# A change to a kernel

A Trainium2 kernel in raw Bass. Each change is traced through the code before it is run; then its result is given, and at the end why.

## The inputs

From the reference program:

~~~python
D_MODEL = 1024
BATCH = 1
SEQ = 1024
DEPTH = 2
GRID_W = 64
CTX_LEN = 256
N_MIXERS = 2
MIXER_MLA = 0
MIXER_CONV = 1
N_A = (DEPTH + 1) // 2
N_B = DEPTH // 2
MLA_HEADS = 8
Q_LORA = 384
KV_LORA = 128
NOPE_DIM = 128
ROPE_DIM = 64
V_DIM = 128
QK_DIM = NOPE_DIM + ROPE_DIM
ROPE_THETA = 10000.0
Q_BLOCK = 128
CONV_WIDTH = 31
FFN_DIM = 2816
FFN_CONV_WIDTH = 3
EPS = 1e-6
kernel_name = "hybrid_mla_conformer_dit_block"
_drawn_inputs = setup_inputs
def setup_inputs(seed: int = 0) -> dict:
    key = jax.random.key(seed)
    ks = iter(jax.random.split(key, 40))
    f32 = jnp.float32
    D = D_MODEL
    def nrm(shape, scale):
        return jax.random.normal(next(ks), shape, f32) * scale
    def gain(shape):
        return 1.0 + nrm(shape, 0.05)
    return {
        "x": nrm((BATCH, SEQ, D), 1.0),
        "c": nrm((BATCH, D), 1.0),
        "ctx": nrm((BATCH, CTX_LEN, D), 1.0),
        "c_ctx": nrm((D,), 1.0),
        "w_mod": nrm((DEPTH, D, 6 * D), 0.5 * D ** -0.5),
        "b_mod": nrm((DEPTH, 6 * D), 0.01),
        "g_pre_mix": gain((DEPTH, D)),
        "g_post_mix": gain((DEPTH, D)),
        "g_pre_ffn": gain((DEPTH, D)),
        "g_post_ffn": gain((DEPTH, D)),
        "mla_w_dqkv": nrm((N_A, D, Q_LORA + KV_LORA + ROPE_DIM), D ** -0.5),
        "mla_g_q": gain((N_A, Q_LORA)),
        "mla_w_uq": nrm((N_A, Q_LORA, MLA_HEADS * QK_DIM), Q_LORA ** -0.5),
        "mla_g_kv": gain((N_A, KV_LORA)),
        "mla_w_ukv": nrm((N_A, KV_LORA, MLA_HEADS * (NOPE_DIM + V_DIM)), KV_LORA ** -0.5),
        "mla_w_o": nrm((N_A, MLA_HEADS * V_DIM, D), (MLA_HEADS * V_DIM) ** -0.5),
        "cv_w_pw1": nrm((N_B, D, 2 * D), D ** -0.5),
        "cv_b_pw1": nrm((N_B, 2 * D), 0.01),
        "cv_w_dw": nrm((N_B, CONV_WIDTH, D), CONV_WIDTH ** -0.5),
        "cv_b_dw": nrm((N_B, D), 0.01),
        "cv_g_ln": gain((N_B, D)),
        "cv_b_ln": nrm((N_B, D), 0.01),
        "cv_w_pw2": nrm((N_B, D, D), D ** -0.5),
        "cv_b_pw2": nrm((N_B, D), 0.01),
        "ffn_w_up": nrm((DEPTH, D, 2 * FFN_DIM), D ** -0.5),
        "ffn_w_dw": nrm((DEPTH, FFN_CONV_WIDTH, 2 * FFN_DIM), FFN_CONV_WIDTH ** -0.5),
        "ffn_b_dw": nrm((DEPTH, 2 * FFN_DIM), 0.01),
        "ffn_w_down": nrm((DEPTH, FFN_DIM, D), FFN_DIM ** -0.5),
    }
def setup_inputs(seed=0):
    import zlib
    import numpy as np
    out = dict(_drawn_inputs(seed))
    spreads = {}
    factors = {'g_pre_mix': 3.317,
     'g_post_mix': 2.821,
     'g_post_ffn': 2.79,
     'mla_g_q': 8.0,
     'mla_g_kv': 3.296,
     'cv_b_pw1': 30.586,
     'cv_b_dw': 22.934,
     'cv_g_ln': 3.549,
     'cv_b_ln': 38.613,
     'cv_b_pw2': 28.891,
     'ffn_b_dw': 8.0}
    for name, (base, spread) in spreads.items():
        noise = np.random.default_rng([zlib.crc32(name.encode()), seed]).standard_normal(out[name].shape)
        drawn = base * np.exp(spread * noise) if base else spread * noise
        out[name] = jnp.asarray(drawn.astype(out[name].dtype))
    for name, factor in factors.items():
        out[name] = (out[name] * factor).astype(out[name].dtype)
    return out
~~~

## The kernel

This version passes the check below. Parts that the changes do not touch are left out, as marked.

~~~python
import math
from contextlib import ExitStack
import concourse.bass as bass
from concourse import mybir
P = 128
D = 1024
L = 1024
CTX = 256
KEYS = L + CTX
CB = D // P
HALF = 512
HEADS = 8
DN_START = 2
# ... lines 14 to 19 left out
FB = 22
GROUPS = FB // 2
# ... lines 22 to 24 left out
U_FFN = (22, 112)
U_PW1, U_PW2 = 88, 104
UNITS = 178
M_DQKV, M_WO, M_PW1, M_PW2 = 0, 6, 58, 74
M_FFN = (14, 82)
V_C, V_CCTX, V_BMOD = 0, 8, 16
V_PREMIX, V_POSTMIX, V_PREFFN, V_POSTFFN = 112, 128, 144, 160
V_GQ, V_GKV, V_BPW1, V_WDW, V_BDW, V_GLN, V_BLN, V_BPW2 = 176, 179, 180, 196, 444, 452, 460, 468
V_FW, V_FB = 476, 740
NV = 828
C_MOD, C_MODX, C_SC, C_EPS, C_MX, C_NM, C_RS, C_RI, C_GV, C_AV, C_AX, C_STD, C_RSTD = (
    0, 96, 112, 128, 129, 137, 145, 153, 161, 169, 177, 185, 195)
NC_SMALL = 205
MODS = 6 * CB
N_MOD, N_A, N_B, N_KV, N_Q = 0, 64, 80, 96, 106
PE_TAPS, PE_TAPS_LAST = 7, 12
F_A, F_T, F_SQ, F_ACC, F_RT, F_MD, F_RAW, F_ACCX, F_END = 0, 8192, 10240, 12288, 13312, 14592, 17664, 19712, 19968
R_H, R_W, R_G, R_END = 0, 16384, 24576, 33792
R_CQ, R_K0, R_V0, R_V1, R_K1, R_PT, R_CKV, R_KR, R_Q = 0, 6144, 8704, 11264, 13824, 20480, 24576, 27136, 29696
def slot_of(u):
    return u % 4 if u < U_HEAD else (u - U_HEAD) % 2 if u < U_WO else (u + 2) % 4
def prior(u):
    return u - 14 if u in (U_WO + 2, U_WO + 3) else u - 2 if U_HEAD <= u <= U_WO + 1 else u - 4
def freed(u):
# ... lines 49 to 57 left out
    at, m0, d0 = u - U_FFN[layer], M_FFN[layer], DN_START + CB * GROUPS * layer
# ... lines 59 to 64 left out
class Chain:
    def __init__(self, engine, sem):
        self.engine, self.sem, self.n, self.term = engine, sem, 0, 0
# ... lines 68 to 71 left out
    def lag(self, ins):
        ins.then_inc(self.sem, 1)
        self.n += 1
        self.engine.wait_ge(self.sem, self.n - 1)
# ... lines 76 to 80 left out
def build(nc, xT, ctxT, units, modw, vecs, ident_d, cs_d, cosd_d, sind_d, outT):
    F32, F32R = mybir.dt.float32, mybir.dt.float32r
    ALU, ACT, AX = mybir.AluOpType, mybir.ActivationFunctionType, mybir.AxisListType
    MUL, ADD, SUB = ALU.mult, ALU.add, ALU.subtract
    xs_d = nc.dram_tensor("residual", (CB, P, L), F32, kind="Internal").ap()
    os_d = nc.dram_tensor("heads_out", (HEADS, P, L), F32, kind="Internal").ap()
    with ExitStack() as ctx:
        F = ctx.enter_context(nc.sbuf_tensor("f32_region", [P, F_END], F32))
        with nc.sbuf_tensor("f32r_region", [P, R_END], F32R) as R:
            pass
        R32 = ctx.enter_context(nc.sbuf_tensor("f32r_region_plain", [P, R_END], F32))
        V = ctx.enter_context(nc.sbuf_tensor("vectors", [P, NV], F32))
        S = ctx.enter_context(nc.sbuf_tensor("small", [P, NC_SMALL], F32))
        ones = ctx.enter_context(nc.sbuf_tensor("ones", [P, P], F32))
        ident = ctx.enter_context(nc.sbuf_tensor("ident", [P, P], F32))
        PS = ctx.enter_context(nc.psum_tensor("psum", [P, 8 * HALF], F32))
        def sem(name):
            return ctx.enter_context(nc.semaphore(name))
        small_in, ctx_in, table_in = sem("small_in"), sem("ctx_in"), sem("table_in")
        x_in = [sem(f"x_in{s}") for s in range(CB // 2)]
        raw_in = [sem(f"raw_in{s}") for s in range(2)]
        w_hi, w_lo = sem("w_hi"), sem("w_lo")
        mm_done, mm_free = sem("mm_done"), sem("mm_free")
        const_set = sem("const_set")
        sq_ready, sq_used = sem("sq_ready"), sem("sq_used")
        acc_ready, sums_out, std_ready, diag_ready, rt_out = (
            sem("acc_ready"), sem("sums_out"), sem("std_ready"), sem("diag_ready"), sem("rt_out"))
        row_ready, cols_out = sem("row_ready"), sem("cols_out")
        silu_c = sem("silu_c")
        mod1_in = [[sem(f"mod1_in{v}_{j}") for j in range(CB // 2)] for v in range(2)]
        mod_in = [sem(f"mod_in{s}") for s in range(2)]
        mod_part, mod_used, mod_acc, mod_mm, mod_out = sem("mod_part"), sem("mod_used"), sem("mod_acc"), sem("mod_mm"), sem("mod_out")
        ht_ready, h_act, h_hi, h_lo = sem("ht_ready"), sem("h_act"), sem("h_hi"), sem("h_lo")
        latent_in, mmx_done, rope_k, lat_scaled, lat_hi, lat_lo = (
            sem("latent_in"), sem("mmx_done"), sem("rope_k"), sem("lat_scaled"), sem("lat_hi"), sem("lat_lo"))
        pj_done, pj_free, pj_t, pj_hi = sem("pj_done"), sem("pj_free"), sem("pj_t"), sem("pj_hi")
        s_done, s_max, s_free, p_ready = sem("s_done"), sem("s_max"), sem("s_free"), sem("p_ready")
        tp_done, tp_hi, tp_lo, pt_free, o_free = sem("tp_done"), sem("tp_hi"), sem("tp_lo"), sem("pt_free"), sem("o_free")
# ... lines 119 to 125 stand in the diff
        sig_ready, diag_in, start_in, taps_done, conv_done, conv_free = (
            sem("sig_ready"), sem("diag_in"), sem("start_in"), sem("taps_done"), sem("conv_done"), sem("conv_free"))
        dve_chain, act_chain, pool_chain = sem("dve_chain"), sem("act_chain"), sem("pool_chain")
        def f(at, n=L):
            return F[:, at:at + n]
        def r(at, n=L):
            return R[:, at:at + n]
        def A(k):
            return f(F_A + k * L)
# ... lines 135 to 140 stand in the diff
            return f(F_RAW + s * L)
        def w(slot, part, at=0, n=L):
            return r(R_W + slot * 2 * L + part * L + at, n)
        def sq(i):
            return f(F_SQ + (i % 2) * L)
        def pair(m):
            return PS[:, (m % 2) * 2 * HALF:(m % 2 + 1) * 2 * HALF]
        def bank(b, n=HALF, at=0):
# ... lines 149 to 155 stand in the diff
        def tap_diag(i, t):
            return f(F_MD + ((i % 2) * PE_TAPS_LAST + t) * P, P)
        def pe_taps(i):
            return PE_TAPS if i < CB - 1 else PE_TAPS_LAST
        def mod1(v, k, n=1):
            return R32[:, R_H + (v * CB + k) * L:R_H + (v * CB + k + n) * L]
        def shift_acc(s):
            return R32[:, 28672 + s * L:28672 + (s + 1) * L]
        def x_at(at, k):
            return R32[:, at + k * L:at + (k + 1) * L]
        def conv_out(i, half=None):
            b = 4 + 2 * (i % 2)
            return PS[:, b * HALF:(b + 2) * HALF] if half is None else bank(b + half)
        CS, ROPET, OST = f(F_SQ), [f(F_SQ + L + i * HALF, HALF) for i in range(2)], [f(F_ACC + i * HALF, HALF) for i in range(2)]
        U = [f(F_T, L + 2 * PAD), f(F_T + L + 2 * PAD, L + 2 * PAD)]
# ... lines 171 to 173 left out
        def G(g, jj, part, half=None):
            at = R_G + (g % 2) * 4 * L + jj * 2 * L + part * L
            return r(at) if half is None else r(at + half * HALF, HALF)
        def wait(engine, s, value):
            if not isinstance(value, int) or value > 0:
                engine.wait_ge(s, value)
        KP = [(0, HALF), (HALF, HALF), (2 * HALF, CTX)]
        PIECES = [("q", 0, HALF), ("qr", 0, HALF), ("k", *KP[0]), ("k", *KP[2]), ("k", *KP[1]),
# ... lines 182 to 215 left out
        def _(pool):
            chain = Chain(pool, pool_chain)
            pool.wait_ge(silu_c, 2)
            pool.wait_ge(mod_used, CB)
            for t in range(10):
                for k in range(2):
                    pool.dma_start(f(F_MD + k * L), modw[t + 2, k]).then_inc(mod_in[k], 16)
                for k in range(CB):
# ... lines 224 to 226 left out
                    if k == 0:
                        pool.wait_ge(mod_mm, t + 1)
                        chain(pool.tensor_scalar(acc, part, S[:, C_SC:C_SC + 1], 1.0, MUL, MUL))
                    else:
                        chain(pool.tensor_scalar(part, part, S[:, C_SC + 2 * k:C_SC + 2 * k + 1], 1.0, MUL, MUL))
                        add = pool.tensor_tensor(acc, acc, part, ADD)
                        if k < CB - 1:
                            chain(add)
                        else:
                            add.then_inc(mod_acc, 1)
                            pool.wait_ge(mod_acc, t + 1)
                    if k + 2 < CB:
# ... lines 239 to 245 stand in the diff
                return 16 * (u // 2 + 1)
            def split(u):
                if u >= UNITS:
                    return
                act.wait_ge(raw_in[u % 2], raw_count(u))
                if prior(u) >= 0:
                    by, count = freed(prior(u))
                    act.wait_ge({"mm": mm_done, "pj": pj_done, "dn": dn_done}[by], count)
                copy(w(slot_of(u), 0), raw(u % 2)).then_inc(w_hi, 1)
            def square(src, n=L):
                wait(act, sq_used, n_sq[0] - 1)
                out = f(F_SQ + (n_sq[0] % 2) * L, n)
                act.activation(out, src, ACT.Square).then_inc(sq_ready, 1)
                n_sq[0] += 1
            def std(at, width, n=CB, b=7, sums=None):
# ... lines 261 to 270 stand in the diff
                if func is not None:
                    act.activation(src, src, func, bias=shift).then_inc(h_act, 1)
                    n_act[0] += 1
                    act.wait_ge(h_act, n_act[0])
                    copy(dst, src).then_inc(h_hi, 1)
                else:
                    act.activation(dst, src, ACT.Identity, bias=shift).then_inc(h_hi, 1)
# ... lines 278 to 283 left out
            act.activation(S[:, C_SC:C_SC + 2 * CB:2], V[:, V_C:V_C + CB], ACT.Silu).then_inc(silu_c, 1)
            act.activation(S[:, C_SC + 1:C_SC + 2 * CB:2], V[:, V_CCTX:V_CCTX + CB], ACT.Silu).then_inc(silu_c, 1)
# ... lines 286 to 333 left out
            def piece_hi(head, par, i):
                kind, start, width = PIECES[i]
                if kind == "qr":
                    act.wait_ge(pj_t, 2 * head + (start // HALF + 1))
                    src = ROPET[start // HALF]
                else:
                    act.wait_ge(pj_done, 10 * head + (i + 1))
                    src = bank(6 + i % 2, width)
# ... lines 342 to 359 left out
            def out_copy(n, par, head):
                act.wait_ge(pt_free, NKB * n + (4 + NKB))
                half = par % 2
# ... lines 363 to 412 left out
            def y_blocks(u0, m0, bias, b, x_src):
                for n in range(CB):
                    split(u0 + n + 3)
                    act.wait_ge(mm_done, m0 + n + 1)
                    if n == 0:
                        fetch(b, x_src, R_G)
                    if bias is None:
                        copy(A(n), pair(n)).then_inc(mm_free, 1)
                    else:
                        act.activation(A(n), pair(n), ACT.Identity, bias=V[:, bias + n:bias + n + 1]).then_inc(mm_free, 1)
                    act.wait_ge(mm_free, m0 + n + 1)
                    square(A(n))
            def fetch(b, x_src, at):
                if b:
# ... lines 427 to 446 stand in the diff
                    u = u0 + c
                    act.wait_ge(raw_in[u % 2], 96 * i + raw_count(u))
                    by, count = freed(prior(u))
                    if by == "mm":
                        act.wait_ge(mm_done, 8 * i + count)
                    if by == "dn" or c < 8:
                        act.wait_ge(dn_done, 2 * CB * i + (count if by == "dn" else d0))
                    copy(w(slot_of(u), 0), raw(u % 2)).then_inc(w_hi, 1)
                def g_part(i, j, g):
                    if j % 2 == 0:
                        wait(act, dn_done, 2 * CB * i + (d0 + CB * (g - 1)))
                    act.wait_ge(gp_ready, 4 * i + (j0 + j + 1))
                    copy(G(g, j % 2, 0), f(F_T + L)).then_inc(g_hi, 1)
                def up(i, g, q):
                    m, j, val = m0 + 4 * g + q, 2 * g + q // 2, q % 2
                    mi, ji = 8 * i + m, 4 * i + j
                    act.wait_ge(mm_done, mi + 1)
                    col = ji + FB * val
# ... lines 465 to 470 left out
                    act.activation(f(F_T + val * L), pair(q), ACT.Identity, scale=V[:, bass.ds(wv + 2 * FB + col, 1)],
                                   bias=V[:, bass.ds(V_FB + layer * 2 * FB + col, 1)]).then_inc(tap_done, 1)
                    if not val:
# ... lines 474 to 476 left out
                        act.activation(f(F_T), f(F_T), ACT.Silu).then_inc(silu_g, 1)
# ... lines 478 to 490 left out
                fetch(b, xs_d, R_H)
                split(u0 + 66)
                split(u0 + 67)
                for c in range(CB):
                    act.wait_ge(dn_free, d0 + CB * (GROUPS - 1) + c + 1)
# ... lines 496 to 502 stand in the diff
                split(U_PW1 + 2 * i + 3)
                split(U_PW1 + 2 * i + 4)
                act.wait_ge(mm_done, M_PW1 + 2 * i + 2)
                act.activation(f(F_SQ + L), pair(1), ACT.Sigmoid,
                               bias=V[:, V_BPW1 + CB + i:V_BPW1 + CB + i + 1]).then_inc(sig_ready, 1)
                if i >= 2:
                    act.wait_ge(conv_done, i - 1)
                for t in range(pe_taps(i)):
                    tap = V_WDW + (TAPS - 1 - t) * CB + i
                    act.activation(tap_diag(i, t), ident[:, :], ACT.Copy, scale=V[:, tap:tap + 1]).then_inc(diag_in, 1)
                act.wait_ge(mm_free, M_PW1 + 2 * i + 2)
                act.activation(A(i), U[i % 2][:, 0:L], ACT.Identity, scale=V[:, V_WDW + i:V_WDW + i + 1],
                               bias=V[:, V_BDW + i:V_BDW + i + 1]).then_inc(start_in, 1)
                if i:
                    act.wait_ge(taps_done, i)
# ... lines 518 to 533 stand in the diff
            n_sq, n_norm, n_h, n_rt, n_row = [0], [0], [0], [0], [0]
            chain = Chain(dve, dve_chain)
            def split(u):
                if u >= UNITS:
                    return
                dve.wait_ge(w_hi, u + 1)
                dve.tensor_tensor(w(slot_of(u), 1), raw(u % 2), w(slot_of(u), 0), SUB).then_inc(w_lo, 1)
            def add_square(first, acc, n=L):
                dve.wait_ge(sq_ready, n_sq[0] + 1)
                src = f(F_SQ + (n_sq[0] % 2) * L, n)
                if first:
                    dve.tensor_copy(acc, src).then_inc(sq_used, 1)
                else:
# ... lines 547 to 572 stand in the diff
                    t = f(F_SQ + (k % 2) * L, n)
                    if shift is None:
                        dve.tensor_tensor(dst_lo(k), t, dst_hi(k), SUB).then_inc(h_lo, 1)
                    else:
                        dve.scalar_tensor_tensor(out=dst_lo(k), in0=t, scalar=shift(k), in1=dst_hi(k), op0=ADD, op1=SUB).then_inc(h_lo, 1)
                for k in range(CB):
                    if k >= 2:
                        dve.wait_ge(h_lo, n_h[0] + k - 1)
                    dve.scalar_tensor_tensor(out=f(F_SQ + (k % 2) * L, n), in0=src(k), scalar=gain(k), in1=rt,
                                             op0=MUL, op1=MUL).then_inc(ht_ready, 1)
                    if k >= 1:
                        lo(k - 1)
                lo(CB - 1)
                n_h[0] += CB
                dve.wait_ge(h_lo, n_h[0])
            dve.memset(ones[:, :], 1.0).then_inc(const_set, 1)
            dve.memset(S[:, :], 0.0).then_inc(const_set, 1)
            dve.wait_ge(const_set, 2)
            dve.memset(S[:, C_EPS:C_EPS + 1], EPS).then_inc(const_set, 1)
# ... lines 592 to 623 left out
            def col(at):
                return lambda k: S[:, at + k:at + k + 1]
# ... lines 626 to 662 left out
            def piece_lo(head, par, i):
                kind, start, width = PIECES[i]
                src = bank(6 + i % 2, width)
                if kind == "qr":
                    dve.wait_ge(pj_done, 10 * head + (i + 1))
                    dve.tensor_tensor(ROPET[start // HALF], src, CS[:, start:start + HALF], MUL).then_inc(pj_t, 1)
                    src = ROPET[start // HALF]
# ... lines 670 to 728 left out
            for trips in half_steps(step):
                with dve.Fori(0, trips) as i:
                    chain.enter(i, 32)
                    for q in range(2, 6):
                        step(4 * i + q, q, i)
                    chain.leave(trips)
# ... lines 735 to 739 left out
            n_h[0] += CB
            dve.wait_ge(h_lo, n_h[0])
            def y_blocks(u0):
                for n in range(CB):
                    split(u0 + n + 3)
# ... lines 745 to 769 stand in the diff
                u0, m0, j0, d0 = U_FFN[layer], M_FFN[layer], FB * layer, DN_START + CB * GROUPS * layer
                def splitr(i, c):
                    u = u0 + c
                    dve.wait_ge(w_hi, 12 * i + (u + 1))
                    dve.tensor_tensor(w(slot_of(u), 1), raw(u % 2), w(slot_of(u), 0), SUB).then_inc(w_lo, 1)
                def g_part(i, j, g):
                    ji = 4 * i + j
                    dve.wait_ge(g_hi, ji + (j0 + 1))
                    dve.tensor_tensor(G(g, j % 2, 1), f(F_T + L), G(g, j % 2, 0), SUB).then_inc(g_lo, 1)
                def taps(i, g, q):
                    m, val = m0 + 4 * g + q, q % 2
                    c = 4 * i + 2 * g + q // 2 + FB * val
                    wv = V_FW + layer * 6 * FB
                    at = F_T + val * L
# ... lines 784 to 786 left out
                    dve.scalar_tensor_tensor(out=f(at, L - 1), in0=PS[:, (q % 2) * L + 1:(q % 2) * L + L],
                                             scalar=V[:, bass.ds(wv + 4 * FB + c, 1)], in1=f(at, L - 1), op0=MUL, op1=ADD).then_inc(mm_free, 1)
                def product(i, g, q):
                    dve.wait_ge(silu_g, 4 * i + 2 * g + q // 2 + (j0 + 1))
                    dve.wait_ge(mm_free, 8 * i + m0 + 4 * g + q + 1)
# ... lines 792 to 850 left out
            def conv_finish(i):
# ... lines 852 to 858 left out
                else:
                    dve.tensor_tensor(f(F_ACC), f(F_ACC), A(i), ADD).then_inc(acc_ready, 1)
            for i in range(CB):
# ... lines 862 to 864 left out
                dve.scalar_tensor_tensor(out=U[i % 2][:, PAD:PAD + L], in0=pair(0), scalar=V[:, V_BPW1 + i:V_BPW1 + i + 1],
                                         in1=f(F_SQ + L), op0=ADD, op1=MUL).then_inc(mm_free, 2)
                split(U_PW1 + 2 * i + 3)
                split(U_PW1 + 2 * i + 4)
                dve.wait_ge(start_in, 2 * i + 2)
                for t in range(2, TAPS - pe_taps(i)):
                    chained = A(i) if t % 2 == 0 else f(F_RT)
                    chain.lag(dve.scalar_tensor_tensor(out=chained, in0=U[i % 2][:, t:t + L],
                                                       scalar=V[:, V_WDW + t * CB + i:V_WDW + t * CB + i + 1],
                                                       in1=chained, op0=MUL, op1=ADD))
                    if t == 12 and i:
                        conv_finish(i - 1)
                dve.wait_ge(dve_chain, chain.n)
                dve.tensor_tensor(A(i), A(i), f(F_RT), ADD).then_inc(taps_done, 1)
# ... lines 879 to 898 stand in the diff
                pe.matmul(out, wh, xl, start=False, stop=False)
                return pe.matmul(out, wh, xh, start=False, stop=last)
            def col_sums(src, at, first, last, n=CB, b=7):
                for c in range(n):
                    mm = pe.matmul(bank(b, 1, at + c), f(src + c * P, P), ones[:, 0:1],
                                   start=first and c == 0, stop=last and c == n - 1)
                return mm
            def square_sums(at, first, last, n=CB, b=7):
                n_sq[0] += 1
# ... lines 908 to 926 stand in the diff
                    n_diag[0] += 1
                    pe.wait_ge(diag_ready, n_diag[0])
                    end = at + width
                    while at < end:
# ... lines 931 to 950 stand in the diff
                    up_block(u, m, slot, par, k)
            def first_two(u, m):
                for k in range(CB + 2):
                    if k < CB:
                        pe.wait_ge(h_lo, n_h[0] + k + 1)
                        up_block(u, m, slot_of(u), m % 2, k)
# ... lines 957 to 962 stand in the diff
            pe.sem_inc(o_free, 1)
            for s in range(2):
                pe.sem_inc(o_stored[s], 16)
            pe.sem_inc(dn_done, DN_START)
            pe.sem_inc(dn_free, DN_START)
            pe.wait_ge(silu_c, 2)
            pe.wait_ge(small_in, 32)
            for k in range(CB):
                pe.wait_ge(mod1_in[1][k // 2], 16)
                for c in range(CB):
                    mm = pe.matmul(bank(1, 2, 2 * c), mod1(1, k)[:, c * P:(c + 1) * P], S[:, C_SC + 2 * k:C_SC + 2 * k + 2],
                                   start=k + c == 0, stop=k + c == 2 * CB - 2)
                mm.then_inc(mod_used, 1)
                if k == 1:
                    n_sq[0] += CB
                    pe.wait_ge(sq_used, n_sq[0])
                    col_sums(F_ACCX, N_B, True, True, CTX // P, 3).then_inc(sums_out, 1)
# ... lines 980 to 982 left out
            pe.wait_ge(sq_used, n_sq[0])
            col_sums(F_ACC, N_A, True, True, b=2).then_inc(sums_out, 1)
            pe.wait_ge(mod_part, 2 * CB)
            for s in range(2):
                mm = mod_sums(shift_acc(s), 0, s * CB)
# ... lines 988 to 992 left out
            for n in range(2):
                for k in range(CB):
                    mm = three(bank(n + 4, CTX), [w(slot_of(n), p, k * P, P) for p in range(2)],
# ... lines 996 to 1007 left out
            def piece(head, par, i, mods=None):
                slot = par % 2
                kind, start, width = PIECES[i]
# ... lines 1011 to 1017 left out
                if kind == "v":
                    for b in range(width // P):
                        at = start + b * P
                        mm = three(out[:, b * P:(b + 1) * P], [r(R_CKV + p * KEYS + at, P) for p in range(2)],
                                   [w(slot, p, 7 * P, P) for p in range(2)], True, True)
                elif kind == "k":
                    mm = three(out, [w(slot, p, 6 * P, P) for p in range(2)],
                               [r(R_CKV + p * KEYS + start, width) for p in range(2)], True, True)
                else:
                    for kb in range(QLORA_B):
                        if i == 0 and isinstance(head, int) and head == 0:
                            pe.wait_ge(lat_lo, kb + 3)
                        mm = three(out, [w(slot, p, (2 * kb + (kind == "qr")) * P, P) for p in range(2)],
# ... lines 1031 to 1033 left out
            def scores(n, par, s, head):
# ... lines 1035 to 1039 left out
                for at, width in KP:
                    three(PS[:, at:at + width], [r(R_Q + p * L + q, P) for p in range(2)],
                          [r(KS[(par // 2) % 2] + p * KEYS + at, width) for p in range(2)], True, False)
                    mm = three(PS[:, at:at + width], [r(R_Q + (2 + p) * L + q, P) for p in range(2)],
                               [r(R_KR + p * KEYS + at, width) for p in range(2)], False, True)
                mm.then_inc(s_done, 1)
            def turn(n, par, kb):
# ... lines 1047 to 1050 left out
                for s in range(4):
                    mm = pe.transpose(bank(3 + kbn % 2, P, s * P), Pt(par, s)[:, kb * P:(kb + 1) * P], ident[:, :])
                mm.then_inc(tp_done, 1)
            def weigh(n, par, kb, head):
# ... lines 1055 to 1060 left out
                mm = three(bank(5), [r(vs + p * KEYS, P) for p in range(2)], [r(pt + p * HALF, HALF) for p in range(2)],
# ... lines 1062 to 1094 left out
                        step(4 * i + q, q, i)
            def boundary(more):
                n_sq[0] += CB - 1
                pe.wait_ge(sq_used, n_sq[0])
                col_sums(F_ACC, N_A, True, False)
# ... lines 1100 to 1109 stand in the diff
            boundary(True)
            def ffn(layer):
                u0, m0, j0, d0 = U_FFN[layer], M_FFN[layer], FB * layer, DN_START + CB * GROUPS * layer
                def mods(t, i):
                    pe.wait_ge(dn_free, 2 * CB * i + d0)
                    pe.wait_ge(mod_acc, t + 1)
                    mod_sums(f(F_MD + 2 * L)).then_inc(mod_mm, 1)
                def down(i, g, u, taken=None):
                    pe.wait_ge(w_lo, 12 * i + (u + 2))
                    pe.wait_ge(g_lo, 4 * i + (j0 + 2 * g + 2))
                    if taken is not None:
                        pe.wait_ge(mod_out, taken)
                    for c in range(CB):
                        pe.wait_ge(dn_free, 2 * CB * i + (d0 + CB * g + c - 1))
                        for jj in range(2):
                            for half in range(2):
                                mm = three(dn(c)[:, half * HALF:(half + 1) * HALF],
# ... lines 1127 to 1135 stand in the diff
                    for g in (1, 2):
                        n0 = u0 + 4 + 6 * (g - 1)
                        if layer == 0 and g == 1:
                            mods(i + 5, i)
                        for q in range(4):
                            up(12 * i + (n0 + q), 8 * i + (m0 + 4 * g + q), slot_of(n0 + q), q % 2)
                        down(i, g - 1, n0 + 4, i + 8 if layer == 0 else None)
                down(0, GROUPS - 1, u0 + 64)
            ffn(0)
            boundary(True)
            def conv(i):
                pe.wait_ge(mm_free, M_PW1 + 2 * i + 2)
                if i >= 2:
                    pe.wait_ge(conv_free, i - 1)
                pe.wait_ge(diag_in, PE_TAPS * i + pe_taps(i))
                n = pe_taps(i)
                for t in range(n):
                    for half in range(2):
# ... lines 1154 to 1160 stand in the diff
                        up(U_PW1 + n, M_PW1 + n, slot_of(U_PW1 + n), n % 2)
                conv(i)
# ... lines 1163 to 1171 stand in the diff
def rope_tables(np):
    quarter = ROPE // 4
    pos = np.arange(L)
    inv = (np.float32(10000.0) ** (-np.arange(quarter, dtype=np.float32) / np.float32(quarter))).astype(np.float32)
    rows = (pos // GRID_W).astype(np.float32)[:, None] * inv
# ... lines 1177 to 1180 left out
def up_units(np, w):
    n = w.shape[1] // P
    return np.ascontiguousarray(w.reshape(CB, P, n, P).transpose(2, 1, 0, 3)).reshape(n, P, D)
# ... lines 1184 to 1239 left out
~~~

## The check

Each version is built for the chip and then run in the instruction-level simulator with its race detector on. The run must end, and the outputs must be finite and agree with the reference within bounds. A version can fail by a data race, a semaphore race, a deadlock, NaN or inf, wrong values, a read of memory that it has not written, or a refusal by the build. The simulator fills memory that was never written with NaN and refuses most reads of bytes that still belong to an earlier tile. The race detector takes semaphore waits and drains, with what follows from them, as order. Queue order serves between TensorE's matmuls and transposes, except in the row-tile case below; on another engine it does not order a compute instruction's write after an earlier compute instruction's read, whatever the distance. It also counts as data races, when nothing orders them, two engines on one PSUM bank and 32-partition quadrant, reads included; two matmuls from different row tiles of one tiling mode into one bank and quadrant; and two Pool instructions in which different Q7 cores both read or both write the same 16 partitions, the cores being counted from each operand's start partition. A wait on an engine's compute instruction covers its earlier compute instructions. Most reads of SBUF or PSUM bytes last written under another tensor's name are refused, padding included.

## Change 1, to the kernel above

~~~diff
--- before.py
+++ after.py
@@ -119,7 +119,7 @@
         o_stored = [sem(f"o_stored{s}") for s in range(2)]
         blk_in = [sem(f"blk_in{k}") for k in range(CB)]
         blk_out = sem("blk_out")
-        y_ready, y_new = sem("y_ready"), sem("y_new")
+        y_new, half_sq, half_used = sem("y_new"), sem("half_sq"), sem("half_used")
         y_zero = sem("y_zero")
         tap_done, silu_g, gp_ready, g_hi, g_lo = sem("tap_done"), sem("silu_g"), sem("gp_ready"), sem("g_hi"), sem("g_lo")
         dn_done, dn_free = sem("dn_done"), sem("dn_free")
@@ -135,6 +135,12 @@
         def h(k, part, half=None):
             at = R_H + part * CB * L + k * L
             return r(at) if half is None else r(at + half * HALF, HALF)
+        def A_half(k, half):
+            return f(F_A + k * L + half * HALF, HALF)
+        def half_slot(n):
+            return f(F_SQ + (n % 4) * HALF, HALF)
+        def t_slot(n):
+            return f(F_T + (n % 4) * HALF, HALF)
         def hx(k, part):
             return r(R_G + part * CB * CTX + k * CTX, CTX)
         def raw(s):
@@ -149,7 +155,10 @@
             return PS[:, b * HALF + at:b * HALF + at + n]
         def dn(c):
             return PS[:, (4 + 2 * (c % 2)) * HALF:(6 + 2 * (c % 2)) * HALF]
-        ROW, SUMROW = F[0:1, F_RT:F_RT + L], PS[0:1, 6 * HALF:8 * HALF]
+        RT_OF = [bank(4), bank(5)]
+        SUMROW = [PS[0:1, (6 + half) * HALF:(7 + half) * HALF] for half in range(2)]
+        ROW = [F[0:1, F_RT + half * HALF:F_RT + (half + 1) * HALF] for half in range(2)]
+        ROWCOLS = [bank(6 + half, CB // 2, N_B) for half in range(2)]
         RT, RTX, RTKV = PS[:, 4 * HALF:6 * HALF], bank(6, CTX), PS[:, 4 * HALF:4 * HALF + KEYS]
         CQ, CKV, KRF = [f(F_A + k * L) for k in range(3)], f(3072, KEYS), f(4352, KEYS)
         COSD, SIND = f(5632), f(6656)
@@ -239,7 +248,7 @@
                         pool.dma_start(part, modw[t + 2, k + 2]).then_inc(mod_in[k % 2], 16)
         @block.scalar
         def _(act):
-            n_sq, n_row, n_h, n_act, n_res = [0], [0], [0], [0], [0]
+            n_sq, n_half, n_h, n_act, n_res = [0], [0], [0], [0], [0]
             def copy(out, in_, scale=1.0):
                 return act.activation(out, in_, ACT.Copy, scale=scale)
             def raw_count(u):
@@ -261,10 +270,13 @@
                 act.wait_ge(*((sq_used, n_sq[0]) if sums is None else (sums_out, sums)))
                 act.activation(S[:, C_STD:C_STD + n], bank(b, n, at), ACT.Sqrt, scale=1.0 / width,
                                bias=S[:, C_EPS:C_EPS + 1]).then_inc(std_ready, 1)
-            def std_row(width):
-                n_row[0] += 1
-                act.wait_ge(sq_used, n_sq[0])
-                act.activation(ROW, SUMROW, ACT.Sqrt, scale=1.0 / width, bias=S[0:1, C_EPS:C_EPS + 1]).then_inc(row_ready, 1)
+            def half_square(src):
+                n_half[0] += 1
+                wait(act, half_used, n_half[0] - 4)
+                act.activation(half_slot(n_half[0] - 1), src, ACT.Square).then_inc(half_sq, 1)
+            def std_row(half, width):
+                act.wait_ge(half_used, n_half[0])
+                act.activation(ROW[half], SUMROW[half], ACT.Sqrt, scale=1.0 / width, bias=S[0:1, C_EPS:C_EPS + 1]).then_inc(row_ready, 1)
             def h_parts(src, dst, shift, func=None):
                 n_h[0] += 1
                 act.wait_ge(ht_ready, n_h[0])
@@ -427,20 +439,26 @@
                     act.wait_ge(blk_out, 16 * CB * b)
                 for k in range(CB):
                     act.dma_start(x_at(at, k), x_src[k]).then_inc(blk_in[k], 16)
-            def residual(out_dst, more, shift):
-                std(N_A, D)
-                for k in range(CB):
-                    n_res[0] += 1
-                    act.wait_ge(y_new, n_res[0])
-                    act.dma_start(out_dst[k], A(k)).then_inc(blk_out, 16)
+            def renorm(out_dst, shift, more=True, func=None):
+                for half in range(2):
+                    for k in range(CB):
+                        n_res[0] += 1
+                        act.wait_ge(y_new, n_res[0])
+                        if half and out_dst is not None:
+                            act.dma_start(out_dst[k], A(k)).then_inc(blk_out, 16)
+                        if more:
+                            half_square(A_half(k, half))
                     if more:
-                        square(A(k))
+                        std_row(half, D)
                 if more:
-                    std_row(D)
-                    for k in range(CB):
-                        h_parts(sq(k), h(k, 0), S[:, shift + k:shift + k + 1])
+                    for half in range(2):
+                        for k in range(CB):
+                            h_parts(t_slot(half * CB + k), h(k, 0, half), shift(k), func)
+            def col(at):
+                return lambda k: S[:, at + k:at + k + 1]
             y_blocks(U_WO, M_WO, None, 0, xT)
-            residual(xs_d, True, C_MOD + 3 * CB)
+            std(N_A, D)
+            renorm(xs_d, col(C_MOD + 3 * CB))
             def ffn(layer, b):
                 u0, m0, j0, d0 = U_FFN[layer], M_FFN[layer], FB * layer, DN_START + CB * GROUPS * layer
                 def splitr(i, c):
@@ -496,7 +514,8 @@
                     square(A(c))
                 split(u0 + 68)
             ffn(0, 1)
-            residual(xs_d, True, C_MOD + MODS)
+            std(N_A, D)
+            renorm(xs_d, col(C_MOD + MODS))
             act.wait_ge(mod_mm, 11)
             act.wait_ge(blk_out, 16 * CB * 2)
             for i in range(CB):
@@ -518,16 +537,13 @@
                 copy(f(F_RT), U[i % 2][:, 1:L + 1], V[:, V_WDW + CB + i:V_WDW + CB + i + 1]).then_inc(start_in, 1)
             act.wait_ge(sums_out, 3)
             act.activation(S[:, C_STD:C_STD + CB], bank(7, CB, N_A), ACT.Copy, scale=1.0 / D).then_inc(std_ready, 1)
-            for k in range(CB):
-                act.wait_ge(y_ready, k + 1)
-                square(A(k))
-            std_row(D)
-            for k in range(CB):
-                h_parts(sq(k), h(k, 0), V[:, V_BLN + k:V_BLN + k + 1], ACT.Silu)
+            renorm(None, lambda k: V[:, V_BLN + k:V_BLN + k + 1], func=ACT.Silu)
             y_blocks(U_PW2, M_PW2, V_BPW2, 2, xs_d)
-            residual(xs_d, True, C_MOD + MODS + 3 * CB)
+            std(N_A, D)
+            renorm(xs_d, col(C_MOD + MODS + 3 * CB))
             ffn(1, 3)
-            residual(outT, False, None)
+            std(N_A, D)
+            renorm(outT, None, more=False)
             act.wait_ge(blk_out, 16 * CB * 4)
         @block.vector
         def _(dve):
@@ -547,26 +563,27 @@
                     wait(dve, sq_used, n_sq[0])
                     dve.tensor_tensor(acc, acc, src, ADD).then_inc(sq_used, 1)
                 n_sq[0] += 1
-            def spread(n=CB, at=F_RT, inverse=True, row=False):
-                if row:
-                    n_row[0] += 1
-                    dve.wait_ge(cols_out, n_row[0])
-                    std = bank(7, n, N_B)
-                else:
-                    n_norm[0] += 1
-                    dve.wait_ge(std_ready, n_norm[0])
-                    std = S[:, C_STD:C_STD + n]
+            def diagonals(at, src, n):
+                dve.tensor_tensor(f(at, n * P).rearrange("p (c n) -> p c n", c=n),
+                                  ident[:, :].unsqueeze(1).to_broadcast([P, n, P]),
+                                  S[:, src:src + n].unsqueeze(2).to_broadcast([P, n, P]), MUL).then_inc(diag_ready, 1)
+                n_rt[0] += 1
+            def spread(n=CB, at=F_RT, inverse=True):
+                n_norm[0] += 1
+                dve.wait_ge(std_ready, n_norm[0])
                 src = C_STD
                 if inverse:
-                    chain(dve.reciprocal(S[:, C_RSTD:C_RSTD + n], std))
+                    chain(dve.reciprocal(S[:, C_RSTD:C_RSTD + n], S[:, C_STD:C_STD + n]))
                     src = C_RSTD
                 for a, b in ([(0, n // 2), (n // 2, n)] if n >= CB else [(0, n)]):
-                    dve.tensor_tensor(f(at + a * P, (b - a) * P).rearrange("p (c n) -> p c n", c=b - a),
-                                      ident[:, :].unsqueeze(1).to_broadcast([P, b - a, P]),
-                                      S[:, src + a:src + b].unsqueeze(2).to_broadcast([P, b - a, P]), MUL).then_inc(diag_ready, 1)
-                n_rt[0] += 1
-            def rt_here():
-                dve.wait_ge(rt_out, n_rt[0])
+                    diagonals(at + a * P, src + a, b - a)
+            def spread_half(half):
+                n_row[0] += 1
+                dve.wait_ge(cols_out, n_row[0])
+                chain(dve.reciprocal(S[:, C_RSTD:C_RSTD + CB // 2], ROWCOLS[half]))
+                diagonals(F_RT + half * HALF, C_RSTD, CB // 2)
+            def rt_here(less=0):
+                dve.wait_ge(rt_out, n_rt[0] - less)
             def h_blocks(src, gain, rt, dst_hi, dst_lo, shift, n=L, done=None):
                 def lo(k):
                     dve.wait_ge(h_hi, n_h[0] + k + 1)
@@ -745,25 +762,54 @@
                     if n < CB - 1:
                         add_square(n == 0, f(F_ACC))
                 n_sq[0] += 1
+            def renorm(make, h_gain=None, h_shift=None):
+                make(0, lambda k: None)
+                rt_here()
+                make(1, lambda k: k == 6 and h_gain is not None and spread_half(0))
+                if h_gain is None:
+                    return
+                def lo(j):
+                    half, k = divmod(j, CB)
+                    dve.wait_ge(h_hi, n_h[0] + j + 1)
+                    out, t, hi = h(k, 1, half), t_slot(j), h(k, 0, half)
+                    if h_shift is None:
+                        dve.tensor_tensor(out, t, hi, SUB).then_inc(h_lo, 1)
+                    else:
+                        dve.scalar_tensor_tensor(out=out, in0=t, scalar=h_shift(k), in1=hi, op0=ADD, op1=SUB).then_inc(h_lo, 1)
+                rt_here()
+                for j in range(2 * CB + 2):
+                    if j < 2 * CB:
+                        half, k = divmod(j, CB)
+                        if j == CB:
+                            rt_here()
+                        wait(dve, h_lo, n_h[0] + j - 3 if j >= 4 else 0)
+                        dve.scalar_tensor_tensor(out=t_slot(j), in0=A_half(k, half), scalar=h_gain(k), in1=RT_OF[half],
+                                                 op0=MUL, op1=MUL).then_inc(ht_ready, 1)
+                    if j >= 2:
+                        lo(j - 2)
+                    if j == 3:
+                        spread_half(1)
+                n_h[0] += 2 * CB
+                dve.wait_ge(h_lo, n_h[0])
             def residual(b, g_post, gate, more, g_pre, scale, shift):
                 gain(C_GV, g_post, gate, 0)
                 if more:
                     gain(C_AV, g_pre, scale, 1)
                 spread()
-                rt_here()
-                for k in range(CB + 1):
-                    if k < CB:
-                        chain.lag(dve.scalar_tensor_tensor(out=A(k), in0=A(k), scalar=S[:, C_GV + k:C_GV + k + 1], in1=RT, op0=MUL, op1=MUL))
-                    else:
-                        dve.wait_ge(dve_chain, chain.n)
-                    if k:
-                        dve.wait_ge(blk_in[k - 1], 16 * (b + 2))
-                        dve.tensor_tensor(A(k - 1), A(k - 1), x_at(R_H if b % 2 else R_G, k - 1), ADD).then_inc(y_new, 1)
-                if more:
-                    n_sq[0] += CB
-                    spread(row=True)
-                    rt_here()
-                    h_blocks(A, col(C_AV), RT, lambda k: h(k, 0), lambda k: h(k, 1), col(shift))
+                rt_here(1)
+                def make(half, between):
+                    for k in range(CB + 1):
+                        if k < CB:
+                            chain.lag(dve.scalar_tensor_tensor(out=A_half(k, half), in0=A_half(k, half), scalar=S[:, C_GV + k:C_GV + k + 1],
+                                                               in1=RT_OF[half], op0=MUL, op1=MUL))
+                        else:
+                            dve.wait_ge(dve_chain, chain.n)
+                        if k:
+                            dve.wait_ge(blk_in[k - 1], 16 * (b + 2))
+                            dve.tensor_tensor(A_half(k - 1, half), A_half(k - 1, half),
+                                              x_at(R_H if b % 2 else R_G, k - 1)[:, half * HALF:(half + 1) * HALF], ADD).then_inc(y_new, 1)
+                        between(k)
+                renorm(make, *((col(C_AV), col(shift)) if more else ()))
             y_blocks(U_WO)
             residual(0, V_POSTMIX, C_MOD + 2 * CB, True, V_PREFFN, C_MOD + 4 * CB, C_MOD + 3 * CB)
             def ffn(layer, b):
@@ -879,20 +925,19 @@
                 dve.wait_ge(taps_done, i + 1)
             conv_finish(CB - 1)
             spread(inverse=False)
-            rt_here()
-            for k in range(CB):
-                dve.tensor_tensor(A(k), A(k), RT, SUB).then_inc(y_ready, 1)
-            n_sq[0] += CB
-            spread(row=True)
-            rt_here()
-            h_blocks(A, lambda k: V[:, V_GLN + k:V_GLN + k + 1], RT, lambda k: h(k, 0), lambda k: h(k, 1), None)
+            rt_here(1)
+            def centre(half, between):
+                for k in range(CB):
+                    dve.tensor_tensor(A_half(k, half), A_half(k, half), RT_OF[half], SUB).then_inc(y_new, 1)
+                    between(k)
+            renorm(centre, lambda k: V[:, V_GLN + k:V_GLN + k + 1])
             y_blocks(U_PW2)
             residual(2, V_POSTMIX + CB, C_MOD + MODS + 2 * CB, True, V_PREFFN + CB, C_MOD + MODS + 4 * CB, C_MOD + MODS + 3 * CB)
             ffn(1, 3)
             residual(3, V_POSTFFN + CB, C_MOD + MODS + 5 * CB, False, None, None, None)
         @block.tensor
         def _(pe):
-            n_sq, n_h, n_diag, n_row = [0], [0], [0], [0]
+            n_sq, n_h, n_diag, n_row, n_half = [0], [0], [0], [0], [0]
             def three(out, w_parts, x_parts, first, last):
                 (wh, wl), (xh, xl) = w_parts, x_parts
                 pe.matmul(out, wl, xh, start=first, stop=False)
@@ -908,19 +953,27 @@
                 pe.wait_ge(sq_ready, n_sq[0])
                 slot = (n_sq[0] - 1) % 2 if n <= CB else 0
                 col_sums(F_SQ + slot * L, at, first, last, n, b).then_inc(sq_used, 1)
-            def square_rows():
-                for k in range(CB):
-                    n_sq[0] += 1
-                    pe.wait_ge(sq_ready, n_sq[0])
-                    for half in range(2):
-                        mm = pe.matmul(SUMROW[:, half * HALF:(half + 1) * HALF], ones[:, 0:1],
-                                       f(F_SQ + (n_sq[0] - 1) % 2 * L + half * HALF, HALF), start=k == 0, stop=k == CB - 1)
-                    mm.then_inc(sq_used, 1)
+            def square_row(k, half):
+                n_half[0] += 1
+                pe.wait_ge(half_sq, n_half[0])
+                pe.matmul(SUMROW[half], ones[:, 0:1], half_slot(n_half[0] - 1), start=k == 0, stop=k == CB - 1).then_inc(half_used, 1)
+            def row_cols(half):
                 n_row[0] += 1
                 pe.wait_ge(row_ready, n_row[0])
-                for c in range(CB):
-                    mm = pe.matmul(bank(7, 1, N_B + c), ROW[:, c * P:(c + 1) * P], ones[0:1, 0:1], start=True, stop=True)
+                for c in range(CB // 2):
+                    mm = pe.matmul(ROWCOLS[half][:, c:c + 1], ROW[half][:, c * P:(c + 1) * P], ones[0:1, 0:1], start=True, stop=True)
                 mm.then_inc(cols_out, 1)
+            def spread_half(half):
+                n_diag[0] += 1
+                pe.wait_ge(diag_ready, n_diag[0])
+                pe.matmul(RT_OF[half], ones[:, :], f(F_RT + half * HALF, HALF), start=True, stop=True).then_inc(rt_out, 1)
+            def renorm():
+                for half in range(2):
+                    for k in range(CB):
+                        if half and k == CB - 1:
+                            spread_half(0)
+                        square_row(k, half)
+                    row_cols(half)
             def spread(n=CB, src=F_RT, b=4):
                 at = 0
                 for width in ([n // 2 * P] * 2 if n >= CB else [n * P]):
@@ -931,20 +984,20 @@
                         step = min(end, (at // HALF + 1) * HALF) - at
                         mm = pe.matmul(bank(b, step, at), ones[:, :], f(src + at, step), start=True, stop=True)
                         at += step
-                mm.then_inc(rt_out, 1)
+                    mm.then_inc(rt_out, 1)
             def mod_sums(acc, b=7, at=N_MOD):
                 for c in range(CB):
                     mm = pe.matmul(bank(b, 1, at + c), acc[:, c * P:(c + 1) * P], ones[:, 0:1], start=True, stop=True)
                 return mm
-            def up_block(u, m, slot, par, k):
-                if k == 0:
+            def up_block(u, m, slot, par, k, halves=(0, 1)):
+                if k == 0 and halves[0] == 0:
                     pe.wait_ge(w_lo, u + 1)
                     if not isinstance(m, int) or m >= 2:
                         pe.wait_ge(mm_free, m - 1)
-                for half in range(2):
+                for half in halves:
                     mm = three(pair(par)[:, half * HALF:(half + 1) * HALF], [w(slot, p, k * P, P) for p in range(2)],
                                [h(k, p, half) for p in range(2)], k == 0, k == CB - 1)
-                if k == CB - 1:
+                if k == CB - 1 and halves[-1] == 1:
                     mm.then_inc(mm_done, 1)
             def up(u, m, slot, par):
                 for k in range(CB):
@@ -957,6 +1010,20 @@
                     if k >= 2:
                         up_block(u + 1, m + 1, slot_of(u + 1), (m + 1) % 2, k - 2)
                 n_h[0] += CB
+            def first_two_halves(u, m):
+                for k in range(CB):
+                    pe.wait_ge(h_lo, n_h[0] + k + 1)
+                    for n in range(2):
+                        up_block(u + n, m + n, slot_of(u + n), (m + n) % 2, k, (0,))
+                    if k == 1:
+                        spread_half(1)
+                for k in range(CB + 2):
+                    if k < CB:
+                        pe.wait_ge(h_lo, n_h[0] + CB + k + 1)
+                        up_block(u, m, slot_of(u), m % 2, k, (1,))
+                    if k >= 2:
+                        up_block(u + 1, m + 1, slot_of(u + 1), (m + 1) % 2, k - 2, (1,))
+                n_h[0] += 2 * CB
             pe.wait_ge(const_set, 3)
             pe.sem_inc(pt_free, 4)
             pe.sem_inc(tp_lo, 2)
@@ -1100,10 +1167,9 @@
                 square_sums(N_A, False, True)
                 spread()
                 if more:
-                    square_rows()
-                    spread()
-            def mixer_out(u0, m0):
-                first_two(u0, m0)
+                    renorm()
+            def mixer_out(u0, m0, first=first_two):
+                first(u0, m0)
                 for n in range(2, CB):
                     up(u0 + n, m0 + n, slot_of(u0 + n), n % 2)
             mixer_out(U_WO, M_WO)
@@ -1127,9 +1193,9 @@
                                            [w(slot_of(u + jj), p, c * P, P) for p in range(2)],
                                            [G(g, jj, p, half) for p in range(2)], jj == 0, jj == 1)
                         mm.then_inc(dn_done, 1)
+                first_two_halves(u0, m0)
                 if layer == 0:
                     mods(4, 0)
-                first_two(u0, m0)
                 for q in range(2, 4):
                     up(u0 + q, m0 + q, slot_of(u0 + q), q % 2)
                 with pe.Fori(0, (GROUPS - 1) // 2) as i:
@@ -1154,7 +1220,7 @@
                         mm = pe.matmul(conv_out(i, half), tap_diag(i, t), U[i % 2][:, TAPS - 1 - t + half * HALF:TAPS - 1 - t + (half + 1) * HALF],
                                        start=t == 0, stop=t == n - 1)
                 mm.then_inc(conv_done, 1)
-            first_two(U_PW1, M_PW1)
+            first_two_halves(U_PW1, M_PW1)
             for i in range(CB):
                 if i < CB - 1:
                     for n in (2 * i + 2, 2 * i + 3):
@@ -1163,9 +1229,8 @@
             pe.wait_ge(acc_ready, 1)
             col_sums(F_ACC, N_A, True, True).then_inc(sums_out, 1)
             spread()
-            square_rows()
-            spread()
-            mixer_out(U_PW2, M_PW2)
+            renorm()
+            mixer_out(U_PW2, M_PW2, first_two_halves)
             boundary(True)
             ffn(1)
             boundary(False)
~~~

### Trace

1. The hunks, in order.
   - Semaphores: `y_ready` goes, `half_sq` and `half_used` come.
   - Views: `A_half`, `half_slot` (F_SQ, four slots of 512), `t_slot` (F_T, four slots of 512).
   - PSUM: `RT_OF` banks 4 and 5, `SUMROW` banks 6 and 7 on partition 0, `ROW` halves in F_RT, `ROWCOLS` columns 80..83 of banks 6 and 7.
   - ACT: `half_square`, `std_row(half)`, `renorm`.
   - DVE: `diagonals`, `spread_half`, `rt_here(less)`, `renorm`, `make`, `centre`.
   - PE: `square_row`, `row_cols`, `spread_half`, `renorm`, a `rt_out` per group, `up_block(halves)`, `first_two_halves`, `mods(4, 0)` moved.

2. Counts of `rt_out`. PE `spread` now increments per width. For n=8 that is two groups of 512, and DVE `diagonals` adds 1 to `n_rt` for each of two. For n < CB both sides count one. `rt_here(1)` therefore waits for bank 4 only, and `rt_here()` between the halves waits for bank 5. The counts agree.

3. Counts of `y_new`, `ht_ready`, `h_hi` and `h_lo`. DVE `make` and `centre` raise `y_new` 8 times per half, and ACT `renorm` adds 16 to `n_res` even with `more=False`. `h_parts` runs 16 times, DVE raises `ht_ready` and `h_lo` 16 times, and `first_two_halves` adds `2 * CB`. `U_WO` keeps `first_two` with 8, matching DVE's `n_h[0] += CB` there. All three engines dropped the eight row squares from `n_sq`, so the parity of F_SQ slots still agrees.

4. Does the loop of waits close on itself? DVE finishes `make(0)` (`y_new` +8); ACT squares eight, PE sums eight, ACT waits `half_used` 8 and writes ROW[0], PE raises `cols_out`. DVE at k=6 of `make(1)` waits for it and then raises `diag_ready`. PE takes square_row 0..6 of half 1, then `spread_half(0)`, then square 7. `square_row(6, 1)` needs `y_new` 15 in this renorm, which comes at k=7 of the residual's `make`, after the k=6 call; that call needs only half 0. No cycle arises there.

5. The second half. DVE's `spread_half(1)` at j=3 follows `lo(1)`. PE at k=1 waits `h_lo` +2, which `lo(1)` gives, then waits `diag_ready`. DVE at j=8 waits that `rt_out`. PE needs `w_lo` and `mm_free` to reach k=1: for U_FFN[0]=22 the y_blocks split reaches 14+7+3=24, for 88 ACT's u0+66..68 gives 88..90, for 104 the conv splits reach 106. The ACT order puts `std_row(1)` before any `h_parts`, so `cols_out` 2 is not held up by them.

6. Bank conflicts. PE's second spread group fills bank 5 while DVE reads bank 4. `spread_half(0)` rewrites bank 4 after `diag_ready`, which follows every `make(0)` read, while DVE reads bank 5. DVE reads ROWCOLS[0] in bank 6 while PE writes SUMROW[1] in bank 7. `row_cols(half)` writes over SUMROW only after ACT's `row_ready`. `spread_half(1)` writes bank 5 after all `make(1)` reads. As the Trainium skill's PSUM page says, engines must be guarded by bank and quadrant; these pairs lie in other banks or behind a wait.

7. Would `mods` collide in bank 7 with the DVE read of ROWCOLS[1]? `mods(4, 0)` now comes after `first_two_halves`, where PE has waited for the `diag_ready` that follows the reciprocal. The moved call holds nothing DVE needs for `h_lo`. DVE's consumer of `mod_mm` is in left-out lines, but `first_two_halves` needs only earlier work. The move closes the collision.

8. F_RT. ACT writes ROW[0] after `half_used` 8, which covers PE's earlier spread reads. DVE writes diagonals there after `cols_out`, covering PE's ROW reads. C_RSTD is rewritten by the reciprocal in `spread_half(1)` after `cols_out` 2; PE's `spread_half(0)`, which waited on the diagonal product reading C_RSTD, precedes that increment.

9. F_SQ slots. `half_square` n waits `half_used` n-4, so slot (n-1)%4 is read out. The first four writes land on the full-size squares; ACT's `std` waited `sq_used`, PE's last read included. In conv, U[1] runs to 8192+2·1054=10300, 60 columns into slot 0; `sums_out` 3 and the `y_new` waits order those reads. Later `square` writes come after `std_row`'s `half_used` wait.

10. F_T slots. DVE at j=4 waits `h_lo` +1, so `lo(0)` is complete, and it waited `h_hi`, hence ACT's in-place Silu and copy. The last reads precede `h_lo` +16, on which PE waits before `mm_done`, so ACT's next FFN writes at F_T are ordered. Are U's zero pads damaged? Their writes are in left-out lines; the old F_SQ blocks already overlapped columns 10285..10300 of U[1], so zeroing before the residual would have failed already.

11. A and x. The DVE read of A_half(k, 0) follows `rt_here`, whose PE matmul came after the squares of half 0. A_half(k, 1) is read after j=8, when PE has consumed all 16. For odd b, x sits in R_H where ACT writes `h`; `ht_ready` follows every `make` read. The output DMA waits y_new of half 1, which comes after half 0 of the same block, and `blk_out` still gains 8×16.

12. Lag in `make`. `spread_half`'s `chain(...)` waits its full count, then k=7's `lag` waits n-1, so block 6 is complete. At k=8 the full count is waited.

13. `up_block`. Halves (0,) wait `w_lo` and `mm_free` at k=0; halves (1,) skip them but use the same freed pair. `mm_done` fires only at k=7 with half 1, first u, then u+1. Each half is its own bank, so the interleaved groups do not clear each other's bits.

14. Operands. Each new DVE instruction has one PSUM input at most; matmul outputs are 512 or 1 columns within one bank. Positions half·512+c·128 match ROWCOLS column c and the diagonal block c, so values are unchanged.

15. Weighing: no fault stands. The riskiest access is the rewrite of bank 4 by `spread_half(0)` during `make(1)`, closed by `pe.wait_ge(diag_ready, n_diag[0])`. The remaining doubt is in left-out lines. The forecast is a pass.

Verdict before the run: it passes the check (chance of passing: 83 in 100).

### Result

The version passed the check.

## Why change 1 passed

A near version failed with a data race:

~~~text
PsumBankConflict: PSUM bank conflict (core 0): DVE READ(psum) and the earlier PE WRITE(psum) both use PSUM bank 7, partitions 0-31, and nothing orders them: the earlier instruction is PE instruction #3808 and engine DVE is only synchronized with PE instructions through #3800.
Prior Instruction I-8808 :  PE Matmult out=[dt.float32@psum_set+3591:[[4096, 128], [1, 1]]] in=[dt.float32@ones_set:[[128, 128], [1, 1]], dt.float32@f32_region_set+17536:[[19968, 128], [1, 128]]] start_tensor_calc=True stop_tensor_calc=True tile_size=(128, 128) tile_position=(0, 0)  update:S[mod_mm]++1
[cut]
~~~

From that version to this one:

~~~diff
--- before.py
+++ after.py
@@ -1194,7 +1194,7 @@
                                            [G(g, jj, p, half) for p in range(2)], jj == 0, jj == 1)
                         mm.then_inc(dn_done, 1)
+                first_two_halves(u0, m0)
                 if layer == 0:
                     mods(4, 0)
-                first_two_halves(u0, m0)
                 for q in range(2, 4):
                     up(u0 + q, m0 + q, slot_of(u0 + q), q % 2)
~~~

The place most easily broken is PSUM bank 7 around `mods(4, 0)`. In `renorm`, `spread_half(1)` on DVE takes the reciprocal straight from `ROWCOLS[1]`, which is `bank(7, CB // 2, N_B)`. DVE waits for `cols_out` before that read. `mod_sums` writes columns 0 to 7 of the same bank.

The passing version issues `first_two_halves(u0, m0)` first. At `k == 1` it calls `spread_half(1)`, whose `pe.wait_ge(diag_ready, n_diag[0])` is met only after DVE's chained reciprocal and the diagonal product. The matmuls of `mods` come behind that wait.

The near version issues `mods` first, with no such wait in between. The message's PE write is at 3591 = 7·512+7, reads 17536 = 14592+2048+7·128 and updates `mod_mm`: the eighth matmul of `mod_sums`. DVE is synchronized through #3800, likely the last matmul of `row_cols(1)`; eight more give #3808. The DVE instruction is not printed; the reciprocal is the likely one.

The rule is in the message and the check, and the Trainium skill's PSUM page agrees: two engines on one bank and quadrant need an order, even at different columns.

On a chip. No chip run of this version is shown, and a pass in the simulator leaves that open.

The trace in hindsight. The forecast was right. Step 7 decided it: it named bank 7, the read of `ROWCOLS[1]` and the `diag_ready` wait that the moved call now stands behind. Recounted: eight plus eight `y_new` per renorm, bank 7 column 7 at 3591, splits reaching 90 and 106, `U[1]` ending at 10300. Step 5's start 14 for `U_WO`, step 10's zero pads and step 12's full wait inside `chain(...)` rest on left-out lines. The pass settles the pad and wait-loop doubts for the simulator only.

To carry over. When a DVE read moves to a PSUM bank that another PE group also writes, check that PE waits on something raised after that read before its next write to the bank, whatever columns are used.
